# A change to a kernel

A Trainium2 kernel in raw Bass. Each change is traced through the code before it is run; then its result is given, and at the end why.

## The inputs

From the reference program:

~~~python
D_MODEL = 1024
BATCH = 1
SEQ = 512
DEPTH = 2
HEAD_DIM = 64
CONV_CH = D_MODEL // 4
CONV_WIDTH = 31
ATT_WIDTH = 3 * D_MODEL // 8
N_ATT_HEADS = ATT_WIDTH // HEAD_DIM
DILATION_PAIRS = ((128, 1), (512, 4), (2048, 16))
ATT_BLOCK = 128
ALIBI_MAX_EXP = 8.0
MASK_VALUE = -1e30
REC_WIDTH = 3 * D_MODEL // 8
REC_KEY_DIM = 64
REC_VAL_DIM = 64
N_REC_HEADS = REC_WIDTH // REC_VAL_DIM
REC_KEY_WIDTH = N_REC_HEADS * REC_KEY_DIM
REC_CHUNK = 64
F_TINY = 1e-30
MIX_WIDTH = CONV_CH + ATT_WIDTH + REC_WIDTH
IN_SPLITS = (CONV_CH, CONV_CH, ATT_WIDTH, ATT_WIDTH, ATT_WIDTH,
             REC_KEY_WIDTH, REC_KEY_WIDTH, REC_KEY_WIDTH, REC_WIDTH, REC_WIDTH)
IN_COLS = sum(IN_SPLITS)
D_FF = ((8 * D_MODEL // 3 + 127) // 128) * 128
FFN_CONV_WIDTH = 3
N_MOD = 6
EPS = 1e-6
BLOCK = 128
ROPE_THETA = 10000.0
A_HEADS = 8
IDX_HEADS = 4
IDX_DIM = 64
TOPK_MAX = 256
B_Q_HEADS = 8
B_KV_HEADS = 2
WINDOW = 128
C_HEADS = 8
A_WIDTH = A_HEADS * HEAD_DIM
def setup_inputs(seed=0):
    out = dict(first_inputs(seed))
    for name, value in second_inputs(seed + 1).items():
        if name != "x":
            out[name + "_2"] = value
    return out
def setup_inputs(seed=0):
    import zlib
    import numpy as np
    out = dict(_drawn_inputs(seed))
    spreads = {}
    factors = {'norm1_w': 3.764,
     'conv_a_b': 8.0,
     'ln_a_w': 7.316,
     'ln_a_b': 8.0,
     'lb_gamma': 4.841,
     'rec_norm_w': 6.353,
     'norm_g_2': 8.0,
     'b_ada_2': 7.24,
     'sinks_2': 8.0,
     'w_br_a_2': 3.764,
     'w_br_b_2': 3.755}
    for name, (base, spread) in spreads.items():
        noise = np.random.default_rng([zlib.crc32(name.encode()), seed]).standard_normal(out[name].shape)
        drawn = base * np.exp(spread * noise) if base else spread * noise
        out[name] = __import__('jax').numpy.asarray(drawn.astype(out[name].dtype))
    for name, factor in factors.items():
        out[name] = (out[name] * factor).astype(out[name].dtype)
    return out
~~~

## The kernel

This version passes the check below. Parts that the changes do not touch are left out, as marked.

~~~python
from contextlib import ExitStack
import numpy as np
import concourse.bass as bass
from concourse import mybir
F32 = mybir.dt.float32
F32R = mybir.dt.float32r
U8 = mybir.dt.uint8
ALU = mybir.AluOpType
ACT = mybir.ActivationFunctionType
S = 512
D = 1024
KD = 8
# ... lines 13 to 27 left out
C_ID, C_ONE, C_BLK, C_NTRI, C_NONE, C_CAUS, C_SWA, C_COS, C_SIN = (
    0, 128, 256, 384, 512, 640, 768, 1024, 1536)
C_W = 2048
# ... lines 31 to 45 left out
    def up(self, name, *events, by=1):
        if name not in self.sems:
            self.sems[name] = self.ctx.enter_context(self.nc.semaphore(name))
            self.n[name] = 0
        self.n[name] += by
        if not self.real:
            for event in events:
                self.table[event] = (self.sems[name], self.n[name])
        return self.sems[name], by
    def up16(self, name, *events):
        return self.up(name, *events, by=16)
    def at(self, *event):
        return self.table[event] if self.real else (None, 0)
    def last(self, name):
        return (self.sems[name], self.n[name]) if self.real and name in self.sems else (None, 0)
# ... lines 61 to 63 left out
    def wait_ge(self, sem, value):
        if sem is not None and value > self.seen.get(sem.name, 0):
            self.seen[sem.name] = value
            self.e.wait_ge(sem, value)
# ... lines 68 to 73 left out
class Memory:
    def __init__(self, nc, ctx):
        base = (nc.sbuf_base + 31) // 32 * 32
        top = nc.sbuf_usable_end // 32 * 32
        at = [base]
        def sb(name, shape, dt=F32):
            t = nc.alloc_sbuf_tensor_at(name, shape, dt, offset=at[0])
            at[0] += (int(np.prod(shape[1:])) * (1 if dt == U8 else 4) + 31) // 32 * 32
            assert at[0] <= top, (name, at[0] - top)
            return t
# ... lines 84 to 86 left out
        self.cst = cst = sb("cst", [128, C_W])
# ... lines 88 to 91 left out
        self.hl = sb("hl", [128, KD, S], F32R)
        self.raw = [sb(f"raw{i}", [128, 2048]) for i in range(NR)]
        self.wh = [sb(f"wh{i}", [128, 2048], F32R) for i in range(NS)]
        self.wl = [sb(f"wl{i}", [128, 2048], F32R) for i in range(NS)]
        self.mod1 = sb("mod1", [128, 96])
        self.mod2 = sb("mod2", [128, 48])
        self.cond = sb("cond", [128, 16])
        self.acoef = sb("acoef", [128, 8])
        self.lbt = sb("lbt", [128, 24])
        self.small = sb("small", [128, 64])
# ... lines 102 to 108 left out
        self.ident = self.cst_r[:, C_ID:C_ID + 128].bitcast(F32)
        self.ones = cst[:, C_ONE:C_ONE + 128]
        self.blk = cst[:, C_BLK:C_BLK + 128]
        self.caus = cst[:, C_CAUS:C_CAUS + 128]
# ... lines 113 to 118 stand in the diff
        self.stage = [sb(f"stage{i}", [128, 2048]) for i in range(8)]
        self.mst = sb("mstage", [128, 896])
        self.squares = sb("squares", [128, KD, S])
        at[0] = work
# ... lines 123 to 142 left out
        at[0] = work
# ... lines 144 to 147 left out
        self.end_sum, self.end_last, self.end_w = end[:, 0:512], end[:, 512:640], end[:, 640:648]
# ... lines 149 to 154 stand in the diff
        self.merged = nc.alloc_sbuf_tensor_at("merged", [128, 8, 512], F32, offset=at[0])
# ... lines 156 to 172 left out
        self.iq = sb("iq", [128, 2, 512])
        self.ik = sb("ik", [128, 512])
        then = at[0]
        at[0] = again
        self.bk = sb("bk", [128, 2, 512])
        self.bv = sb("bv", [128, 4, 128])
        at[0] = max(then, at[0])
# ... lines 180 to 184 left out
        self.stt2 = sb("stt2", [128, 16])
# ... lines 186 to 193 stand in the diff
        y, low = {"a": (self.aq, self.aq_r), "b": (self.bq, self.bq_r), "c": (self.cq, self.cq_r)}[nm]
# ... lines 195 to 211 left out
    def piece(self, where, p, x):
# ... lines 213 to 219 stand in the diff
    "iv": (("ACT", 0.4, True),), "g": (("ACT", 0.6, True), ("DVE", 0.7, True)), "qk": (("ACT", 0.6, True),),
    "a": (("ACT", 0.6, True), ("DVE", 0.9, True)), "rd": (("DVE", 1.2, True), ("PE", 1.8, True), ("ACT", 1.2, False)),
# ... lines 222 to 251 left out
class Order:
    def __init__(self, plan):
        self.plan, self.units, self.split, self.used = plan, [], 0, 0
        self.late, self.old = [], 0
        self.main_free, self.side_free, self.split_end = [0.0], [0.0], {}
        self.clock = {"PE": 0.0, "ACT": 0.0, "DVE": 0.0, "POOL": 0.0, "DMA": 0.0}
    def put(self, *unit):
        self.units.append(unit)
        if unit[0] == "banks":
            self.main_free, self.side_free = [0.0] * len(unit[1]), [0.0] * len(unit[2])
    def sums(self, n=None):
# ... lines 263 to 265 left out
    def split_one(self):
        if self.split >= len(self.plan):
# ... lines 268 to 277 stand in the diff
            self.run(("adap" if self.plan[j]["long"] else "ada", j))
            self.late.append(self.plan[j]["chunk"])
            return True
        if self.plan[j]["kind"] == "two":
# ... lines 282 to 288 stand in the diff
        self.used += 1
        fresh = list(self.late)
# ... lines 291 to 298 left out
    def run(self, unit, when=0.0):
        self.put(*unit)
        for _ in range(side_banks(unit)):
            when = max(when, self.side_free.pop(0))
        if unit[0] == "part":
            _, x, n, tile = unit
            if x == 0 or tile[0] == "a" and 2 * x == n:
                when = max(when, self.main_free.pop(0), self.split_end.get(tile[-1], 0.0))
        elif unit[0] in ("iw", "bvt"):
            when = max(when, self.main_free.pop(0))
        done = when
        for engine, us, counts in cost_of(unit):
            when = self.clock[engine] = max(self.clock[engine], when) + us
            if counts:
                done = when = when + 0.15
        self.side_free += [done] * side_banks(unit)
        if unit[0] in IN_MAIN_BANK:
            self.main_free += [done] * (2 if unit[0] == "a" else 1)
        if unit[0] == "split":
            self.split_end[unit[1]] = done
        return done
    def weave(self, mains, *sides, done=(), ahead=AHEAD, weight=WEIGHT, behind=0.0):
        self.clock = dict.fromkeys(self.clock, max(self.clock.values()))
        done, parts = {unit: self.clock["PE"] + behind for unit in done}, []
# ... lines 323 to 365 left out
SELAT = {1: 0, 2: 256, 3: 640}
# ... lines 367 to 411 left out
def tensor_program(e, X):
    M, up, at, go, plan = X.M, X.tally.up, X.tally.at, Go(e), X.plan
# ... lines 414 to 417 left out
    def take(pool, key):
        ids = pools[pool]
        b = ids[turn[pool] % len(ids)]
        turn[pool] += 1
        claim(b, key)
        return ps[b]
# ... lines 424 to 427 left out
        X.bank[key] = b
    def mm(o, a, b, start, stop):
        return e.matmul(o, a, b, start=start, stop=stop, skip_group_check=True)
# ... lines 431 to 452 left out
        wh, wl = chunk(j, x)
# ... lines 454 to 461 left out
    def early(tag, j, k0, k1):
        tiles_ = early_tiles(tag)
        for b, (key, _, _, _) in zip(EARLY_BANKS, tiles_):
# ... lines 465 to 467 left out
        go.wait_ge(*at("wl", j))
        for kk in range(k0, k1):
            go.wait_ge(*at("el", tag, kk))
            for b, (key, x, c0, n) in zip(banks_, tiles_):
                m = thrice(b[0:n, :], chunk(j, x), kk, c0, n, M.eh[:, kk, :], M.el[:, kk, :], kk == 0, kk == KD - 1)
                if kk == KD - 1:
                    m.then_inc(*up("pe_early", ("early", key), ("w_used", j)))
    def adasum(chunk_):
# ... lines 476 to 496 stand in the diff
            go.wait_ge(*at("square_sum", tag, k))
            mm(ps[7][:, :], M.ones, M.nrm[:, 0, :], True, True).then_inc(*up("pe_square", ("squared", tag, k)))
# ... lines 499 to 507 left out
    def square(tag, k):
# ... lines 509 to 654 left out
        raw = M.rawt[X.slot["bv", l]]
# ... lines 656 to 708 left out
    def index_scores(l, i, h):
# ... lines 710 to 713 left out
        mm(b[:, 0:n], M.iq[r, h // 2, 128 * i:128 * i + 128], M.ik[r, 0:n], True, True).then_inc(*up("pe_index", ("ts", l, i, h)))
    def banks(main, side):
# ... lines 716 to 722 stand in the diff
    for who in ("sv", "c0"):
        go.wait_ge(*at("loaded", who))
# ... lines 725 to 728 left out
        elif kind in parts:
            parts[kind](*rest_)
def scalar_program(e, X):
    M, up, at, last, go, plan = X.M, X.tally.up, X.tally.at, X.tally.last, Go(e), X.plan
# ... lines 733 to 735 left out
    def act(o, a, f, **k):
        return e.activation(o, a, f, **k)
    def bank(*key):
        return ps[X.bank.get(key, 0)]
# ... lines 740 to 744 left out
        X.slot[key] = n
# ... lines 746 to 749 left out
    def raw_slot(key, *events):
        n = raw_turn[0] % 2
        raw_turn[0] += 1
        X.slot[key] = n
        for event in raw_free[n]:
            go.wait_ge(*at(*event))
        raw_free[n] = list(events)
# ... lines 757 to 763 stand in the diff
        cc = M.vec("c", 0, 16)
        go.wait_ge(*at("small", "consts"))
        act(M.small[:, 0:16], cc, ACT.Sigmoid).then_inc(*up("act_start", ("cond_s",)))
        lnexp()
# ... lines 768 to 773 stand in the diff
        go.wait_ge(*at("raw", j))
        if p["split_before"] is not None:
            go.wait_ge(*at("w_used", p["split_before"]))
        for x, (c0, c1) in enumerate(M.split_parts(p)):
            act(M.wh[s][:, c0:c1], M.raw[p["slot"]][:, c0:c1], ACT.Copy).then_inc(*up("act_wh", ("wh", j, x)))
    def first_square(tag, k):
        go.wait_ge(*at("loaded", "x", k // 2))
        act(M.squares[:, k, :], M.xT[:, k, :], ACT.Square).then_inc(*up("act_square", ("square", tag, k)))
    def square(tag, k):
# ... lines 783 to 786 left out
    def inv_rms(tag):
        rr, sq, eps = M.rr[:, :], ("sq", tag), M.epsc
        if tag == ("m3", 0):
            sq, eps = ("sqw", ("fin", 0)), M.epsq
# ... lines 791 to 798 left out
    def modulate(tag, before, k0=0, k1=KD):
        tmps, shift = modulate_tmps(M, tag), shift_of(M, tag)
# ... lines 801 to 815 left out
        for o, (key, _, _, _) in enumerate(early_tiles(tag)):
# ... lines 817 to 918 left out
        n, two = 128 * len(keys_of(cfg, i)), of_pair(c, i)
# ... lines 920 to 929 left out
            go.wait_ge(*at("s3", *tile_before(cfg, l, c, i)))
# ... lines 931 to 955 left out
        for ch in (ch0, ch0 + 1):
# ... lines 957 to 971 left out
        dst, sc, name = (M.cq, 0.125, "q_c") if nm == "cq" else (M.ck, 1.0, "k_c")
# ... lines 973 to 975 left out
        dst, name = (M.cv, "v_c") if nm == "cv" else (M.av, "v_a")
# ... lines 977 to 999 left out
        raw = raw_slot(("bv", l), ("bvt", l))
# ... lines 1001 to 1007 left out
        raw = raw_slot(("gate", l, nm, c), ("gated", l, nm, c))
# ... lines 1009 to 1022 left out
        raw = M.ahead(nm, o)
# ... lines 1024 to 1054 left out
    def c_values(l, c, u):
        n, t0 = (256, 0) if u == 0 else (128, 128 * (u + 1))
        go.wait_ge(*at("c3", l, c, u))
        act(M.cq[:, c, t0:t0 + n], bank("c3", l, c, u)[:, 0:n], ACT.Copy).then_inc(
            *up("act_values", ("out", ("c3", l, c, u)), ("att", "c", l, c)))
    def index_scores(l, i, h):
        n = 128 * (i + 1)
        go.wait_ge(*at("ts", l, i, h))
        before = (l, i, h - 2) if h > 1 else (l, i - 1, h + 2) if i > 1 else None
# ... lines 1064 to 1070 stand in the diff
             "bkc": bk_copy, "bv": bv, "bvt": bv_turn, "gate": gate, "gs": mixer_split, "mg": merge_gate, "c1": c_scores, "ch": c_high, "c2": c_after, "c3": c_values,
             "ts": index_scores}
    e.dma_start(M.sv[:, :], X.T["sv"]).then_inc(*X.tally.up16("sv_in", ("loaded", "sv")))
    e.dma_start(M.cst[:, 0:256], X.T["cst"][:, 0:256]).then_inc(*X.tally.up16("c0_in", ("loaded", "c0")))
    for who in ("sv", "c0"):
        go.wait_ge(*at("loaded", who))
    for kind, *rest_ in X.order:
        if kind in parts:
# ... lines 1079 to 1090 left out
def shift_of(M, tag):
    what, l = tag
# ... lines 1093 to 1101 stand in the diff
    return shift_of(M, (what, l))
# ... lines 1103 to 1112 left out
def vector_program(e, X):
    M, up, at, last, go, plan = X.M, X.tally.up, X.tally.at, X.tally.last, Go(e), X.plan
    ps = M.ps
    acc_turn = {}
    def bank(*key):
        return ps[X.bank.get(key, 0)]
    def tt(o, a, b, op):
        return e.tensor_tensor(o, a, b, op)
# ... lines 1121 to 1153 left out
    def split(j):
        p = plan[j]
        s = p["split"]
        for x, (c0, c1) in enumerate(M.split_parts(p)):
# ... lines 1158 to 1160 left out
    def products(chunk_, v):
        acc = M.adaacc[X.acc[chunk_]]
        if X.acc_before[chunk_] is not None:
            go.wait_ge(*at("sums", X.acc_before[chunk_]))
        by = factors(M, at, go, chunk_)
        ts(acc[:, :], v[:, 0, :], by[:, 0:1], None, ALU.mult).then_inc(*up("dve_ada"))
        for k in range(1, KD):
# ... lines 1168 to 1212 stand in the diff
    def weigh_square(tag, k):
        w, weight = M.vec("fin", 0, KD), M.end_w
# ... lines 1215 to 1228 left out
    def square(tag, k):
# ... lines 1230 to 1243 left out
        which, m = {"m1": (1, 0), "m2": (1, 3), "m3": (2, 0)}[what]
        mod, c = (M.mod1, 48 * l + 8 * m) if which == 1 else (M.mod2, 24 * l)
# ... lines 1246 to 1249 left out
        which, m, _, scale = modulation(tag)
# ... lines 1251 to 1267 left out
        for key, _, _, _ in early_tiles(tag):
# ... lines 1269 to 1271 left out
    def modulate(tag, before, k0=0, k1=KD):
        shift = modulation(tag)[2]
# ... lines 1274 to 1290 left out
        src = M.mixed[k] if tag[0] == "o1" else M.merged[:, k, :]
# ... lines 1292 to 1370 left out
        T, blocks, once = totals(lv), [[2 * n, m], [1, n]], [[2, m], [0, n]]
# ... lines 1372 to 1421 left out
        two = of_pair(c, i)
# ... lines 1423 to 1429 left out
        two = of_pair(c, i)
# ... lines 1431 to 1438 left out
        two = of_pair(c, i)
# ... lines 1440 to 1459 left out
        mod, c = (M.mod1, 48 * l + 16) if which == 1 else (M.mod2, 24 * l + 16)
# ... lines 1461 to 1475 left out
        for ch in (ch0, ch0 + 1):
# ... lines 1477 to 1492 left out
    def final(tag, w, k0=0, k1=KD):
        go.wait_ge(*at("rr", tag))
        rr = M.fin_rr if w == "fin" else M.rr[:, :]
        for k in range(k0, k1):
            stt(M.xT[:, k, :], M.xT[:, k, :], M.vec(w, k), rr, ALU.mult, ALU.mult).then_inc(
                *up("dve_x", ("xf", ("m3", 0) if w == "fin" else "out", k)))
    def rest(l, nm, c):
# ... lines 1500 to 1505 stand in the diff
        tt(dst, dst, turned, ALU.add).then_inc(*up("dve_rope", ("roped", l, nm, c), (
            {"iq": "q_i", "aq": "q_a", "ak": "k_a", "bq": "q_b"}.get(nm, "k"), l, c)))
# ... lines 1508 to 1511 left out
    def gate(l, nm, c, j):
        y = M.mixer(nm, c)[0]
        raw = M.rawt[X.slot.get(("gate", l, nm, c), 0)][:, :]
# ... lines 1515 to 1523 left out
    def branch(l, nm, o, j):
        raw = M.ahead(nm, o)
        if raw is None:
            raw = M.rawt[X.slot.get(("mg", l, nm, o), 0)][:, :]
        go.wait_ge(*at("mg_tanh", l, nm, o))
        go.wait_ge(*at("main", ("br", l, nm, o)))
        dst = M.merged[:, o, :] if nm == "c" else raw
# ... lines 1531 to 1549 left out
    def top_rounds(l, i, r0, r1):
# ... lines 1551 to 1558 left out
            e.match_replace(sc, M.m8[:, :], sc, -3e38).then_inc(*up("dve_index"))
# ... lines 1560 to 1566 stand in the diff
             "c1": c_scores, "ts": index_scores, "tr": top_rounds}
    for who in ("sv", "c0"):
        go.wait_ge(*at("loaded", who))
    for kind, *rest_ in X.order:
        if kind in parts:
            parts[kind](*rest_)
def gpsimd_program(e, X):
    M, up, at, last, go, plan = X.M, X.tally.up, X.tally.at, X.tally.last, Go(e), X.plan
    def loaded():
        go.wait_ge(*at("loaded", "c1"))
    def bias(l, c):
        go.wait_ge(*(at("biased", "1", l, c - 1) if c else at("hl", ("m1", l), KD - 1)))
        for h in range(2):
            e.dma_start(M.Gb[h], X.T["gb"][2 * c + h, :, :]).then_inc(*X.tally.up16("bias_in", ("bias", l, c)))
    def rope(l, nm, c, c0, n, j):
        dst, r = rope_of(M, nm, c)
        go.wait_ge(*at("rope_raw", l, nm, c))
        if nm == "bk":
# ... lines 1585 to 1590 stand in the diff
        for b in range(2):
            low, high = sticks_rounded(M, c, u, b)
# ... lines 1593 to 1613 stand in the diff
            go.wait_ge(*at("strewn", j, h))
            e.tensor_tensor(v, v, weights, ALU.mult).then_inc(*up("pool_ada"))
            go.wait_ge(*last("pool_ada"))
            e.tensor_tensor(v[:, 0:2, :], v[:, 0:2, :], v[:, 2:4, :], ALU.add).then_inc(*up("pool_ada"))
            go.wait_ge(*last("pool_ada"))
            if h == 0:
                if X.acc_before[p["chunk"]] is not None:
                    go.wait_ge(*at("sums", X.acc_before[p["chunk"]]))
                e.tensor_tensor(acc[:, :], v[:, 0, :], v[:, 1, :], ALU.add).then_inc(*up("pool_ada"))
            else:
                e.tensor_tensor(v[:, 0, :], v[:, 0, :], v[:, 1, :], ALU.add).then_inc(*up("pool_ada"))
# ... lines 1625 to 1630 stand in the diff
        go.wait_ge(*at("weighed", l, i, 3))
        e.affine_select(out=M.sel[:, a0:a0 + 128], in_=M.sel[:, a0:a0 + 128], compare_op=ALU.is_ge, fill=-BIG, base=0,
                        pattern=[[-1, 128]], channel_multiplier=1).then_inc(*up("pool_index", ("index_masked", l, i)))
    def branch(l, nm, o, j):
        if nm != "c":
            go.wait_ge(*at("branched", l, nm, o))
            go.wait_ge(*at("merged", l, "c" if nm == "a" else "a", o))
            raw = M.ahead(nm, o)
# ... lines 1639 to 1645 stand in the diff
        if kind in parts:
            parts[kind](*rest_)
def sync_program(e, X):
    M, T, up16, at, go, plan = X.M, X.T, X.tally.up16, X.tally.at, Go(e), X.plan
# ... lines 1650 to 1668 stand in the diff
        n, r = X.slot.get(("rope", l, nm, c), 0), rope_of(M, nm, c)[1]
# ... lines 1670 to 1673 left out
        if turned_behind_c(l, nm):
            go.wait_ge(*at("main", ("br", l, "c", KD - 1)))
        for to in range(r.start, r.stop, 32):
            src = to + 32 if to % 64 == 0 else to - 32
            e.dma_start(M.t1s[n][to:to + 32, :], M.rawt[n][src:src + 32, :]).then_inc(*up16(f"turned_in{n}", ("rope_turned", l, nm, c)))
    xv = T["xT"].rearrange("(k p) s -> p k s", p=128)
    for k in range(0, KD, 2):
        e.dma_start(M.xT[:, k:k + 2, :], xv[:, k:k + 2, :]).then_inc(*up16(f"x_in{k}", ("loaded", "x", k // 2)))
    first(0, 2)
    loads, free = [(j, p) for j, p in enumerate(plan) if not p["strewn"]], {None}
    while loads and loads[0][1]["raw_before"] in free:
        load(*loads.pop(0))
# ... lines 1686 to 1696 stand in the diff
    for k in range(0, KD, 4):
        go.wait_ge(*at("xf", "out", k + 3))
# ... lines 1699 to 1715 stand in the diff
            if strewn and strewn["layer"] == layer:
                strewn["next"] = j
            p["first"] = not (strewn and strewn["layer"] == layer)
            strewn = p
# ... lines 1720 to 1733 left out
        if p["join"]:
            p["views"] = [(0, p["pieces"][0][0], width)]
        if p["kind"] == "two":
# ... lines 1737 to 1743 stand in the diff
    scores, rest, tiles = [], [], [(c, i) for c in range(n) for i in range(NT)]
# ... lines 1745 to 1747 left out
        after = first(c) + ([("gb", l, c)] if bias else [])
# ... lines 1749 to 1757 left out
           ("pair", 1), ("pair", 2), ("qk", 2), ("g", 0), ("g", 1), ("g", 2))]
# ... lines 1759 to 1773 stand in the diff
    o.put("loaded")
    for tile in z:
        o.put("part", 3, 4, tile)
# ... lines 1777 to 1794 left out
        before = [("rl", l, p - 1, 0)] if p else None
# ... lines 1796 to 1809 left out
    for kind, c in BLOCK1[l][1:]:
# ... lines 1811 to 1813 left out
        last = [("rl", l, p - 1, 8)] if p else []
# ... lines 1815 to 1827 left out
    rows = [(("row", ("o1", l), k), [after, ("g", l, 2)]) for k, after in
            ((5, ("g", l, 0)), (2, ("s3", "1", l, 0, 3)), (6, ("g", l, 1)), (3, ("s3", "1", l, 1, 3)), (0, ("ln4", l)),
             (1, ("ln4", l)), (4, ("s3", "1", l, 2, 3)), (7, ("rn", l, 2)))]
    o.weave(mains, rec, scores, att, conv, rows, done=done, behind=BEHIND if l else 0.0)
# ... lines 1832 to 1867 left out
def order_ffn(o, l):
    begun = order_early(o, ("m2", l), ("upg", l, 0), ("o1", l))
    late = []
    def settle(n=0):
        while len(late) > n:
# ... lines 1873 to 1878 stand in the diff
            for x in range(2):
                o.put("ge", l, ch + x)
            for x in range(2):
                o.put("uv", l, ch + x, j)
                settle()
                late.append(ch + x)
# ... lines 1885 to 1919 left out
def order_block2(o, l):
# ... lines 1921 to 1926 left out
    mains, late = [], [("rest", l, "iq", 0), ("rest", l, "iq", 1)]
# ... lines 1928 to 1930 left out
    def main(units, parts, key=None, after=None):
# ... lines 1932 to 1936 left out
    def tiles(units, parts, key, after=None):
        for n, unit in enumerate(units):
            main([unit], parts, None if n else key, None if n else after)
    def rope(nm, c, key, n=128, after=None):
        main([("rope", l, nm, c, 128 * (c % 2), n)], 4, key, after)
        late.append(("rest", l, nm, c))
    for chunk in BLOCK2[l][1:]:
# ... lines 1944 to 1948 left out
        elif nm in ("cv", "av"):
            tiles([("v2", l, nm, x, tb) for tb in range(NT)], 2, (nm, l, x))
        elif nm in ("aq", "ak", "bq"):
# ... lines 1952 to 1969 left out
                tiles([("br", l, nm[0], 2 * x + c) for c in range(2)], 2, (nm[0] + "br", l, x))
# ... lines 1971 to 1978 left out
    index, last = [], []
# ... lines 1980 to 1983 left out
    for cfg in "ab":
        first = [("tr", l, 3, 15, 16), wide, ("v2", l, "av", 1, 3)] if cfg == "a" else [("bkc", l), ("bvt", l), ("s3", "a", l, 3, 3)]
# ... lines 1986 to 1989 left out
def order_rows3(o, l):
    for k in range(KD):
# ... lines 1992 to 1998 stand in the diff
    for l in range(2):
# ... lines 2000 to 2007 left out
class Work:
    def __init__(self, nc, ctx, T, out):
        self.T, self.out = T, out
        self.tally = Tally(nc, ctx)
        self.M = Memory(nc, ctx)
        self.plan = prepared(make_plan(T))
        self.first = first_chunks(T)
# ... lines 2015 to 2021 stand in the diff
    with ExitStack() as ctx:
        X = Work(nc, ctx, T, out)
# ... lines 2024 to 2043 left out
def make_plan(T):
    plan = []
    def src(w, l, k0, k, c0, n):
        return k, n, w[l, k0 * 128:(k0 + k) * 128, c0:c0 + n].rearrange("(k p) n -> p k n", p=128)
    def add(key, *pieces, kind="two", join=False):
# ... lines 2049 to 2059 stand in the diff
        def g(c):
# ... lines 2061 to 2074 left out
        for kind, c in BLOCK1[l]:
# ... lines 2076 to 2078 left out
    def ffn(l):
        def up(c0, n):
            for ch in range(c0, c0 + n, 2):
                add(("upg", l, ch), (T["w_up"], l, 0, KD, 128 * ch, 256))
                add(("upv", l, ch), (T["w_up"], l, 0, KD, FF + 128 * ch, 256))
        def down(g, n):
            for c in range(4):
                add(("down", l, g, c), (T["w_down"], l, 8 * g, n, 256 * c, 256))
        up(0, 8)
        up(8, 8)
        down(0, 8)
        up(16, 6)
        down(1, 8)
        down(2, 6)
    def block2(l):
        w = T["w_in_2"]
        at = {"cq": CQ, "ck": CK, "cv": CV, "iq": IQ, "ik": IK, "aq": AQ, "ak": AK, "av": AV, "bq": BQ, "bkv": BK,
              "cg": CG, "ag": AG, "bg": BG, "cm": MC, "am": MA, "bm": MB}
        for chunk in BLOCK2[l]:
            nm, x = (chunk[:-1], int(chunk[-1])) if chunk[-1].isdigit() else (chunk, 0)
            if nm[1] == "n":
                add((nm[0] + "m", l, x), (w, l, 0, KD, at[nm[0] + "m"] + 256 * x, 256))
            elif nm[1] != "p":
                add((nm, l) + ((x,) if chunk != nm else ()), (w, l, 0, KD, at[nm] + 256 * x, 68 if nm == "ik" else 256))
            if nm[1] in ("m", "p"):
                add((nm[0] + "br", l, x), (T[f"w_br_{nm[0]}_2"], l, 0, 4, 256 * x, 256))
        for c in range(4):
            add(("out", 2, l, c), (T["w_out_2"], l, 0, KD, 256 * c, 256))
    def shift(what, l):
        if what == "m1":
            return [(("shift", what, l), (T["w_in"], l, 0, KD, 2048, 128), (T["w_in"], l, 0, KD, 2432, 128))]
        return [(("shift", what, l), (T["w_up"], l, 0, KD, 0, 256) if what == "m2" else (T["w_in_2"], l, 0, KD, IQ, 256))]
    for weights, extra, skip, n in (
# ... lines 2112 to 2119 stand in the diff
    return plan
# ... lines 2121 to 2141 left out
    mult = (ad <= 64).astype(int) + ((d % 4 == 0) & (ad <= 256)) + ((d % 16 == 0) & (ad <= 1024))
# ... lines 2143 to 2148 left out
_BIGS = ["w_ada", "w_in", "w_out", "w_up", "w_down", "w_ada_2", "w_in_2", "w_br_a_2", "w_br_b_2", "w_br_c_2", "w_out_2"]
def kernel(**inputs):
    import numpy as _np
    import concourse.bacc as _bacc
# ... lines 2153 to 2159 stand in the diff
    gam = x["lb_gamma"].reshape(2, 2, 3, 128)
    parts = [columns(x["c"]), columns(x["c_2"]), columns(x["b_ada"]), columns(x["b_ada_2"]), columns(x["norm1_w"]),
# ... lines 2162 to 2170 left out
    T = {n: nc.dram_tensor("in_" + n, a.shape, _mybir.dt.from_np(a.dtype), kind="ExternalInput").ap() for n, a in arrays.items()}
# ... lines 2172 to 2175 left out
~~~

## The check

Each version is built for the chip and then run in the instruction-level simulator with its race detector on. The run must end, and the outputs must be finite and agree with the reference within bounds. A version can fail by a data race, a semaphore race, a deadlock, NaN or inf, wrong values, a read of memory that it has not written, or a refusal by the build. The simulator fills memory that was never written with NaN and refuses most reads of bytes that still belong to an earlier tile. The race detector takes semaphore waits and drains, with what follows from them, as order. Queue order serves between TensorE's matmuls and transposes, except in the row-tile case below; on another engine it does not order a compute instruction's write after an earlier compute instruction's read, whatever the distance. It also counts as data races, when nothing orders them, two engines on one PSUM bank and 32-partition quadrant, reads included; two matmuls from different row tiles of one tiling mode into one bank and quadrant; and two Pool instructions in which different Q7 cores both read or both write the same 16 partitions, the cores being counted from each operand's start partition. A wait on an engine's compute instruction covers its earlier compute instructions. Most reads of SBUF or PSUM bytes last written under another tensor's name are refused, padding included.

## Change 1, to the kernel above

~~~diff
--- before.py
+++ after.py
@@ -113,6 +113,7 @@
         self.swab = self.cst_r[:, C_SWA:C_SWA + 256].bitcast(F32)
         self.cos = cst[:, C_COS:C_COS + 512]
         self.sin = cst[:, C_SIN:C_SIN + 512]
+        self.across = [cst[:, C_COS:C_COS + 1024]]
         self.epsc = self.small[:, 60:61]
         self.onec = self.small[:, 61:62]
         self.epsq = self.small[:, 62:63]
@@ -149,6 +150,7 @@
         self.ug = [sb(f"ug{i}", [128, 512]) for i in range(4)]
         self.uv = [sb(f"uv{i}", [128, 512]) for i in range(3)]
         self.strewn = [sb(f"strewn{i}", [128, 4, 256])[:, :, :] for i in range(2)]
+        self.across.append(sb("across2", [128, 1024])[:, :])
         at[0] = work
         self.cq_r = rounded("cq_r", [128, 4, 512], at[0])
         self.cq = sb("cq", [128, 4, 512])
@@ -186,8 +188,6 @@
     def shifted(self, tag):
         c = 34 + 4 * ("m1", "m2", "m3").index(tag[0]) + 2 * tag[1]
         return self.small[:, c:c + 2]
-    def turned(self, chunk_):
-        return chunk_[0] != 1 or chunk_[1] > 0 or chunk_[2] > 3
     def vec(self, name, i, n=1):
         return self.sv[:, SV_AT[name] + i:SV_AT[name] + i + n]
     def mixer(self, nm, c):
@@ -213,7 +213,7 @@
         off, k, n = p["views"][x]
         return where[:, off:off + k * n].rearrange("p (k n) -> p k n", k=k)
 COST = {
-    "part": (("PE", 1.38, True),), "split": (("ACT", 1.9, True), ("DVE", 2.3, True)), "ada": (("DVE", 4.0, True),), "adap": (("POOL", 10.0, True),),
+    "part": (("PE", 1.38, True),), "split": (("ACT", 1.9, True), ("DVE", 2.3, True)), "ada": (("DVE", 4.0, True),), "adat": (("DVE", 2.6, True),), "adas": (("DVE", 2.6, True),), "adap": (("POOL", 10.0, True),),
     "adasum": (("PE", 0.25, True), ("DVE", 0.2, True)),
     "z": (("ACT", 0.6, True),), "q": (("ACT", 0.6, True), ("DVE", 0.7, True)), "zs": (("ACT", 2.2, True), ("DVE", 2.5, True)),
     "ra": (("ACT", 2.4, True),),
@@ -268,10 +268,10 @@
             return False
         j = self.split
         self.split += 1
+        if self.plan[j]["kind"] == "adat":
+            self.run(("adas" if self.plan[j]["strewn"] else "adat", j))
+            return True
         if self.plan[j]["kind"] == "ada":
-            if self.plan[j]["chunk"][0] == "shift":
-                assert not any(c[0] != "shift" and c[2] in ((12, 13, 14, 15) if self.plan[j]["chunk"][1] == "m2" else (0, 1, 2, 3))
-                               for c in self.late)
             if len(self.late) > 1:
                 self.run(("adasum", self.late.pop(0)))
                 self.old = max(self.old - 1, 0)
@@ -282,7 +282,7 @@
             self.run(("split", j))
         return False
     def use(self, key, alone=False):
-        while self.plan[self.used]["kind"] == "ada":
+        while self.plan[self.used]["kind"] != "two":
             self.used += 1
         j = self.used
         assert self.plan[j]["key"] == key, (self.plan[j]["key"], key)
@@ -476,21 +476,21 @@
         b = take("side", ("ada", chunk_))
         acc = M.adaacc[X.acc[chunk_]]
         go.wait_ge(*at("acc", chunk_))
-        if M.turned(chunk_):
-            go.wait_ge(*at("rounded"))
-            e.transpose(b[:, 0:128], acc[:, 0:128], M.ident)
-            e.transpose(b[:, 128:256], acc[:, 128:256], M.ident).then_inc(*up("pe_ada", ("sums", chunk_)))
-            return
-        mm(b[:, 0:1], acc[:, 0:128], M.ones[:, 0:1], True, True)
-        mm(b[:, 1:2], acc[:, 128:256], M.ones[:, 0:1], True, True).then_inc(*up("pe_ada", ("sums", chunk_)))
-    def ada_quick(n):
-        chunk_, v = X.first[n]["chunk"], M.stage[n][:, :].rearrange("p (k n) -> p k n", k=KD)
-        b = take("side", ("ada", chunk_))
-        go.wait_ge(*at("stage", n))
-        go.wait_ge(*at("small", "cond"))
-        for k in range(KD):
-            m = mm(b[:, 0:256], M.cond[:, k:k + 1].broadcast_to([128, 128]), v[:, k, :], k == 0, k == KD - 1)
-        m.then_inc(*up("pe_ada", ("sums", chunk_)))
+        go.wait_ge(*at("rounded"))
+        e.transpose(b[:, 0:128], acc[:, 0:128], M.ident)
+        e.transpose(b[:, 128:256], acc[:, 128:256], M.ident).then_inc(*up("pe_ada", ("sums", chunk_)))
+    def spread(which):
+        for h in range(2):
+            b = take("side", ("cb", which, h))
+            go.wait_ge(*at("small", "cond"))
+            go.wait_ge(*at("loaded", "c0"))
+            if which == 2:
+                go.wait_ge(*at("rounded"))
+            for k in range(4):
+                c = 8 * (which - 1) + 4 * h + k
+                m = mm(b[:, 128 * k:128 * k + 128], M.cond[:, c:c + 1].broadcast_to([128, 128]),
+                       M.cst[:, C_ID:C_ID + 128] if which == 1 else M.ident, True, True)
+            m.then_inc(*up("pe_ada", ("spread", which, h)))
     def first_square(tag, k):
         if k == KD - 1:
             claim(7, ("sq", tag))
@@ -716,7 +716,7 @@
         pools["main"], pools["side"] = list(main), list(side)
     tiles = {"z": z, "q": q, "iv": iv, "g": g, "qk": qk, "a": a, "cqk": cqk, "v2": v2, "rope": rope, "bv": bv, "gate": gate,
              "mg": merge_gate, "br": branch}
-    parts = {"early": early, "adasum": adasum, "adaq": ada_quick, "adaqp": ada_quick, "sq": square, "sqf": first_square, "rd": rec_diagonal, "rl": rec_level, "ro": rec_out, "rn": rec_norm,
+    parts = {"early": early, "adasum": adasum, "cb": spread, "sq": square, "sqf": first_square, "rd": rec_diagonal, "rl": rec_level, "ro": rec_out, "rn": rec_norm,
              "ln1": ln_mean, "ln2": ln_var, "s1": scores, "s2": turn_scores, "s3": values, "out": out, "ug": up_gate,
              "uv": up_value, "down": down, "iw": iw, "bvt": bv_turn, "c1": c_scores, "c2": c_after,
              "c3": c_values, "ts": index_scores, "banks": banks}
@@ -757,7 +757,6 @@
         return M.rawt[n][:, :]
     def loaded():
         go.wait_ge(*at("loaded", "c1"))
-        go.wait_ge(*at("mods", (1, 0, 7)))
         for o, n in ((C_ID, 128), (C_NTRI, 256), (C_SWA, 256)):
             act(M.cst_r[:, o:o + n], M.cst[:, o:o + n], ACT.Copy).then_inc(*up("act_consts", ("rounded",)))
     def start():
@@ -768,6 +767,13 @@
         go.wait_ge(*at("small", "lb_in"))
         act(M.small[:, 22:28], M.small[:, 22:28], ACT.Exp)
         act(M.small[:, 28:34], M.small[:, 28:34], ACT.Exp).then_inc(*up("act_start", ("lb_exp",)))
+    def spread(which):
+        if which == 2:
+            go.wait_ge(*at("hl", ("m2", 1), KD - 1))
+        for h in range(2):
+            go.wait_ge(*at("spread", which, h))
+            act(M.across[which - 1][:, 512 * h:512 * h + 512], bank("cb", which, h)[:, :], ACT.Copy).then_inc(
+                *up("act_across", ("out", ("cb", which, h)), ("cond_row", which)))
     def split(j):
         p = plan[j]
         s = p["split"]
@@ -1064,7 +1070,7 @@
         go.wait_ge(*(at("weighed", *before) if before else at("hl", ("m3", 1), KD - 1) if l else at("rr", ("fin", 0))))
         act(M.nrm[:, h % 2, 0:n], bank("ts", l, i, h)[:, 0:n], ACT.Relu).then_inc(
             *up("act_index", ("out", ("ts", l, i, h)), ("relu", l, i, h)))
-    parts = {"start": start, "loaded": loaded, "split": split, "sq": square, "sqf": first_square, "mod": modulate, "rms": inv_rms, "row": row,
+    parts = {"cb": spread, "start": start, "loaded": loaded, "split": split, "sq": square, "sqf": first_square, "mod": modulate, "rms": inv_rms, "row": row,
              "er": early_row, "em": early_mend, "z": z, "q": q, "iv": iv, "g": g, "qk": qk, "a": a, "zs": gates, "rd": rec_diagonal, "rl": rec_level, "ra": rec_across, "ro": rec_out,
              "rn": rec_norm, "ln1": ln_mean, "ln2": ln_var, "ln3": ln_gate, "sx": exponents, "s2": turn_scores, "s3": values,
              "lnexp": out_begins, "ug": up_gate, "ge": gelu, "uv": up_value, "fs": up_split, "cqk": cqk, "v2": v2, "rope": rope, "ikc": ik_copy,
@@ -1093,9 +1099,6 @@
     return (M.mod1[:, 48 * l:48 * l + 8] if what == "m1" else M.mod1[:, 48 * l + 24:48 * l + 32] if what == "m2"
             else M.mod2[:, 24 * l:24 * l + 8])
 def factors(M, at, go, chunk):
-    if chunk[0] != "shift":
-        go.wait_ge(*at("small", "cond"))
-        return M.cond[:, 0:8] if chunk[0] == 1 else M.cond[:, 8:16]
     what, l = chunk[1:]
     for j in range(4):
         go.wait_ge(*at("mods", (2 if what == "m3" else 1, l, 12 + j if what == "m2" else j)))
@@ -1168,45 +1171,37 @@
             go.wait_ge(*last("dve_ada"))
             stt(acc[:, :], v[:, k, :], by[:, k:k + 1], acc[:, :], ALU.mult, ALU.add).then_inc(
                 *up("dve_ada", *[("acc", chunk_)] if k == KD - 1 else []))
+    def along(chunk_, h, rows):
+        which, l, j = chunk_
+        dst, bias, per = (M.mod1, "bada", 48) if which == 1 else (M.mod2, "bada2", 24)
+        col = l * per + 2 * j + h
+        go.wait_ge(*at("cond_row", which))
+        return e.tensor_tensor_reduce(rows, rows, M.across[which - 1], 1.0, M.vec(bias, col), ALU.mult, ALU.add, dst[:, col:col + 1])
     def ada_first(n):
         chunk_ = X.first[n]["chunk"]
         go.wait_ge(*at("stage", n))
-        products(chunk_, M.stage[n][:, :].rearrange("p (k n) -> p k n", k=KD))
+        for h in range(2):
+            along(chunk_, h, M.stage[n][:, 1024 * h:1024 * h + 1024]).then_inc(*up("dve_mod", ("mods", chunk_)))
+    def ada_rows(j):
+        p = plan[j]
+        go.wait_ge(*at("raw", j))
+        for h in range(2):
+            along(p["chunk"], h, M.raw[p["slot"]][:, 1024 * h:1024 * h + 1024]).then_inc(*up("dve_mod", ("mods", p["chunk"])))
+    def ada_strewn(j):
+        p = plan[j]
+        for h in range(2):
+            go.wait_ge(*at("strewn", j, h))
+            along(p["chunk"], h, M.strewn[h].rearrange("p k n -> p (k n)")).then_inc(
+                *up("dve_mod", ("strewn_read", j, h), ("mods", p["chunk"])))
     def ada(j):
         p = plan[j]
         go.wait_ge(*at("raw", j))
         products(p["chunk"], M.piece(M.raw[p["slot"]], p, 0))
     def adasum(chunk_):
-        which, l, j = chunk_
         turned = bank("ada", chunk_)[:, 0:256].rearrange("p (x t) -> p x t", x=2)
         go.wait_ge(*at("sums", chunk_))
-        if which == "shift":
-            e.tensor_reduce(M.shifted(chunk_[1:]), turned, mybir.AxisListType.X, ALU.add).then_inc(
-                *up("dve_mod", ("out", ("ada", chunk_)), ("mods", chunk_)))
-            return
-        dst, bias, per = (M.mod1, "bada", 48) if which == 1 else (M.mod2, "bada2", 24)
-        col = l * per + 2 * j
-        if M.turned(chunk_):
-            summed = bank("ada", chunk_)[:, 256:258]
-            e.tensor_reduce(summed, turned, mybir.AxisListType.X, ALU.add).then_inc(*up("dve_mod"))
-            go.wait_ge(*last("dve_mod"))
-            tt(dst[:, col:col + 2], summed, M.vec(bias, col, 2), ALU.add).then_inc(
-                *up("dve_mod", ("out", ("ada", chunk_)), ("mods", chunk_)))
-            return
-        tt(dst[:, col:col + 2], bank("ada", chunk_)[:, 0:2], M.vec(bias, col, 2), ALU.add).then_inc(
+        e.tensor_reduce(M.shifted(chunk_[1:]), turned, mybir.AxisListType.X, ALU.add).then_inc(
             *up("dve_mod", ("out", ("ada", chunk_)), ("mods", chunk_)))
-    def ada_quick(n):
-        chunk_ = X.first[n]["chunk"]
-        b = bank("ada", chunk_)
-        sums, own = (b[:, c:c + 256].rearrange("p (x t) -> p x t", x=2) for c in (0, 256))
-        dst, bias = M.mod1[:, 2 * chunk_[2]:2 * chunk_[2] + 2], M.vec("bada", 2 * chunk_[2], 2)
-        go.wait_ge(*at("sums", chunk_))
-        tt(own, sums, M.cst[:, C_ID:C_ID + 128].rearrange("p (x t) -> p x t", x=1).broadcast_to([128, 2, 128]), ALU.mult).then_inc(
-            *up("dve_mod"))
-        go.wait_ge(*last("dve_mod"))
-        e.tensor_reduce(dst, own, mybir.AxisListType.X, ALU.add).then_inc(*up("dve_mod", ("out", ("ada", chunk_))))
-        go.wait_ge(*last("dve_mod"))
-        tt(dst, dst, bias, ALU.add).then_inc(*up("dve_mod", ("mods", chunk_)))
     def mods(which, l, m):
         for j in range(4 * m, 4 * m + 4):
             go.wait_ge(*at("mods", (which, l, j)))
@@ -1500,6 +1495,7 @@
         dst, r = rope_of(M, nm, c)
         turned = M.t1s[X.slot.get(("rope", l, nm, c), 0)][r, :]
         go.wait_ge(*at("rope_turned", l, nm, c))
+        go.wait_ge(*at("loaded", "turns"))
         tt(turned, turned, M.sin[r, :], ALU.mult).then_inc(*up("dve_rope"))
         go.wait_ge(*last("dve_rope"))
         go.wait_ge(*at("rope_cos", l, nm, c))
@@ -1560,7 +1556,7 @@
         if r1 == 16:
             go.wait_ge(*last("dve_index"))
             ts(sc, sc, -2e38, -8 * BIG, ALU.is_gt, ALU.mult).then_inc(*up("dve_index", ("sel", l, i)))
-    parts = {"start": start, "loaded": loaded, "split": split, "ada0": ada_first, "adaq": ada_quick, "adaqm": ada_quick, "ada": ada, "adasum": adasum, "sq": square, "sqf": first_square,
+    parts = {"start": start, "loaded": loaded, "split": split, "ada0": ada_first, "adat": ada_rows, "adas": ada_strewn, "ada": ada, "adasum": adasum, "sq": square, "sqf": first_square,
              "es": early_scale, "er": early_row, "ed": early_mend, "mod": modulate, "row": row, "q": q, "g": g, "a": a, "cv": conv, "ln1": ln_mean, "ln3": ln_scale, "ln4": ln_out,
              "zs": gates, "rd": rec_diagonal, "rl": rec_level, "rn": rec_norm, "s1": scores, "sx": exponents, "sn": normalize, "out": out, "ug": up_gate,
              "uv": up_value, "fs": up_split, "down": down, "final": final, "rest": rest, "iw": iw, "gate": gate, "gs": mixer_split, "br": branch,
@@ -1585,6 +1581,7 @@
             go.wait_ge(*at("ts", l, 3, 3))
         if nm == "bq" and l == 0:
             go.wait_ge(*at("xf", ("m3", 0), KD - 1))
+        go.wait_ge(*at("loaded", "turns"))
         e.tensor_tensor(dst, M.rawt[X.slot.get(("rope", l, nm, c), 0)][r, :], M.cos[r, :], ALU.mult).then_inc(
             *up("pool_rope", ("rope_cos", l, nm, c)))
     def c_low(l, c, u):
@@ -1593,21 +1590,36 @@
             go.wait_ge(*at("c_high", l, c, u, b))
             e.tensor_tensor(low, sticks(M, c, u, b)[0], high.bitcast(F32), ALU.subtract).then_inc(*up("pool_c", ("c_low", l, c, u)))
     def ada_load(j, h):
-        go.wait_ge(*last("pool_ada"))
-        c = 0
-        for src in plan[j]["srcs"]:
-            n = src.shape[-1]
-            e.dma_start(M.strewn[h][:, :, c:c + n], src[:, 4 * h:4 * h + 4, :]).then_inc(
-                *X.tally.up16(f"strewn_in{h}", ("strewn", j, h)))
-            c += n
+        p, c = plan[j], 0
+        for src in p["srcs"]:
+            if p["kind"] == "adat":
+                e.dma_start(M.strewn[h].rearrange("p k n -> p (k n)"), src[:, h, :]).then_inc(
+                    *X.tally.up16(f"strewn_in{h}", ("strewn", j, h)))
+            else:
+                n = src.shape[-1]
+                e.dma_start(M.strewn[h][:, :, c:c + n], src[:, 4 * h:4 * h + 4, :]).then_inc(
+                    *X.tally.up16(f"strewn_in{h}", ("strewn", j, h)))
+                c += n
+    def ada_begins(p, j):
+        if p["first"]:
+            go.wait_ge(*at("s3", "1", p["layer"], 2, 3))
+            for h in range(2):
+                ada_load(j, h)
+    def ada_strewn(j):
+        p = plan[j]
+        ada_begins(p, j)
+        for h in range(2):
+            if p["next"] is not None:
+                go.wait_ge(*at("strewn_read", j, h))
+                ada_load(p["next"], h)
+        if p["chunk"] == (1, 1, 23):
+            go.wait_ge(*at("mods", p["chunk"]))
+            e.dma_start(M.cst[:, C_COS:C_W], X.T["cst"][:, C_COS:C_W]).then_inc(*X.tally.up16("turns_in", ("loaded", "turns")))
     def ada(j):
         p = plan[j]
         acc = M.adaacc[X.acc[p["chunk"]]]
         by = factors(M, at, go, p["chunk"])
-        if p["first"]:
-            go.wait_ge(*at("s3", "1", p["layer"], 2, 3))
-            for h in range(2):
-                ada_load(j, h)
+        ada_begins(p, j)
         for h in range(2):
             v = M.strewn[h]
             weights = by[:, 4 * h:4 * h + 4].rearrange("p (k n) -> p k n", n=1).broadcast_to([128, 4, 256])
@@ -1625,6 +1637,7 @@
                 go.wait_ge(*last("pool_ada"))
                 e.tensor_tensor(acc[:, :], acc[:, :], v[:, 0, :], ALU.add).then_inc(*up("pool_ada", ("acc", p["chunk"])))
             if p["next"] is not None:
+                go.wait_ge(*last("pool_ada"))
                 ada_load(p["next"], h)
     def index_mask(l, i):
         a0 = SELAT[i] + 128 * i
@@ -1639,7 +1652,7 @@
             if raw is None:
                 raw = M.rawt[X.slot.get(("mg", l, nm, o), 0)][:, :]
             e.tensor_tensor(M.merged[:, o, :], M.merged[:, o, :], raw, ALU.add).then_inc(*up("pool_merge", ("merged", l, nm, o)))
-    parts = {"loaded": loaded, "adap": ada, "gb": bias, "rope": rope, "ch": c_low, "tm": index_mask, "br": branch}
+    parts = {"loaded": loaded, "adap": ada, "adas": ada_strewn, "gb": bias, "rope": rope, "ch": c_low, "tm": index_mask, "br": branch}
     for who in ("sv", "c0"):
         go.wait_ge(*at("loaded", who))
     for kind, *rest_ in X.order:
@@ -1650,19 +1663,19 @@
     turned_free = [None, None]
     def first(n0, n1):
         for n in range(n0, n1):
-            e.dma_start(M.stage[n][:, :].rearrange("p (k n) -> p k n", k=KD), X.first[n]["src"]).then_inc(
+            e.dma_start(M.stage[n][:, :].rearrange("p (k n) -> p k n", k=2), X.first[n]["src"]).then_inc(
                 *up16(f"stage_in{n}", ("stage", n)))
     def load(j, p):
         if j == 2:
             first(2, len(X.first))
         if j == 3:
-            e.dma_start(M.cst[:, 256:C_W], T["cst"][:, 256:C_W]).then_inc(*up16("c1_in", ("loaded", "c1")))
+            e.dma_start(M.cst[:, 256:C_COS], T["cst"][:, 256:C_COS]).then_inc(*up16("c1_in", ("loaded", "c1")))
             e.dma_start(M.mst[:, :], T["msk"]).then_inc(*up16("m_in", ("loaded", "m")))
         i = p["slot"]
         if p["raw_before"] is not None:
             before = plan[p["raw_before"]]
             go.wait_ge(*(at("acc", before["chunk"]) if before["kind"] == "ada" else
-                         at("wl", p["raw_before"])))
+                         at("mods", before["chunk"]) if before["kind"] == "adat" else at("wl", p["raw_before"])))
         for view, src in zip(p["loads"], p["srcs"]):
             e.dma_start(view(M.raw[i]), src).then_inc(*up16(f"raw_in{i}", ("raw", j)))
     def rope(l, nm, c):
@@ -1686,11 +1699,11 @@
     for n, (kind, *rest_) in enumerate(X.order):
         if kind == "rope":
             rope(*rest_[:3])
-        elif kind in ("split", "ada", "adap"):
+        elif kind in ("split", "ada", "adat"):
             free.add(rest_[-1])
         if kind == "split" and X.order[n + 1][:1] == ("em",) and X.order[n + 1][1][0] == "m3":
             continue
-        if kind in ("split", "ada", "adap") or kind == "rope" and rest_[1:3] == ["iq", 1]:
+        if kind in ("split", "ada", "adat") or kind == "rope" and rest_[1:3] == ["iq", 1]:
             while loads and loads[0][1]["raw_before"] in free:
                 load(*loads.pop(0))
     ov = X.out.rearrange("(k p) s -> p k s", p=128)
@@ -1699,17 +1712,17 @@
         e.dma_start(ov[:, k:k + 4, :], M.xT[:, k:k + 4, :]).then_inc(*up16("out_stored", ("stored",)))
     go.wait_ge(*at("stored"))
 def first_chunks(T):
-    return [{"chunk": (1, 0, j), "src": T["w_ada"][0, :, 256 * j:256 * j + 256].rearrange("(k p) n -> p k n", p=128)}
+    return [{"chunk": (1, 0, j), "src": T["w_ada"][0, 256 * j:256 * j + 256, :].rearrange("(h p) k -> p h k", p=128)}
             for x in range(4) for j in (4 + x, x)]
 def prepared(plan):
     last_in = [None] * NS
     splits = 0
     raw_in, layer, long_, strewn = [None] * NR, None, False, None
     for j, p in enumerate(plan):
-        if p["kind"] != "ada":
+        if p["kind"] == "two":
             was, long_ = long_, p["key"][0] in ("upg", "upv", "down")
             layer = p["key"][1] if long_ and not was else layer
-        p["long"], p["strewn"] = long_, long_ and p["kind"] == "ada"
+        p["long"], p["strewn"] = long_, long_ and p["kind"] != "two"
         p["halved"] = p["key"][0] in ("am", "bm", "cm")
         if p["strewn"]:
             p["layer"], p["next"] = layer, None
@@ -1737,7 +1750,7 @@
             s = p["split"] = splits % NS
             p["split_before"], last_in[s] = last_in[s], j
             splits += 1
-        if p["kind"] == "ada":
+        if p["kind"] != "two":
             p["chunk"] = p["key"]
     return plan
 def head_steps(cfg, l, n, first, bias=False):
@@ -1759,15 +1772,14 @@
 def order_first_pair(o):
     tag, z, q = ("m1", 0), [], None
     for x in range(4):
+        o.put("ada0", 2 * x)
         o.put("ada0", 2 * x + 1)
-        o.put("adaq" if x else "adaqm", 2 * x)
         if x:
             for tile in z + [q]:
                 o.put("part", x - 1, 4, tile)
         if x == 0:
             j = o.use(("z", 0, 0), True)
             z, q = [("z", 0, 0, 0, j), ("z", 0, 0, 1, j)], ("q", 0, 0, j + 1)
-        o.put("adasum", (1, 0, x))
         o.put("mod", tag, None, 2 * x, 2 * x + 2)
         if x == 0:
             o.split_one()
@@ -1873,6 +1885,8 @@
             o.put("fs", l, late.pop(0))
     def up(c0, n):
         for ch in range(c0, c0 + n, 2):
+            if l and ch == 2:
+                o.put("cb", 2)
             o.put("ug", l, ch, o.use(("upg", l, ch)) if ch else begun)
             settle()
             j = o.use(("upv", l, ch))
@@ -1992,7 +2006,7 @@
         o.put("row", ("o3", l), k)
 def make_order(o, first):
     o.put("start")
-    o.put("adaqp", 0)
+    o.put("cb", 1)
     for k in range(KD):
         o.put("sqf", ("m1", 0), k)
     o.put("rms", ("m1", 0))
@@ -2015,7 +2029,7 @@
         self.order = make_order(Order(self.plan), self.first)
         self.bank, self.slot = {}, {}
         self.acc, self.acc_before = {}, {}
-        chunks = [p["chunk"] for p in self.first[1::2]] + [p["chunk"] for p in self.plan if p["kind"] == "ada"]
+        chunks = [p["chunk"] for p in self.plan if p["kind"] == "ada"]
         for n, c in enumerate(chunks):
             self.acc[c], self.acc_before[c] = n % 2, chunks[n - 2] if n > 1 else None
 def build(nc, T, out):
@@ -2049,11 +2063,14 @@
         plan.append({"kind": kind, "key": key, "pieces": [src(*p) for p in pieces], "join": join})
     def ada(which, l, ms):
         w = T["w_ada"] if which == 1 else T["w_ada_2"]
-        return [((which, l, j), (w, l, 0, KD, 256 * j, 256)) for m in ms for j in range(4 * m, 4 * m + 4)]
+        return [((which, l, j), w[l, 256 * j:256 * j + 256, :].rearrange("(h p) k -> p h k", p=128)) for m in ms for j in range(4 * m, 4 * m + 4)]
     def strew(extra, first, n):
         for i, (key, *pieces) in enumerate(extra):
             at = min(first + (i + 1) * n // len(extra) + i, len(plan))
-            plan.insert(at, {"kind": "ada", "key": key, "pieces": [src(*p) for p in pieces], "join": len(pieces) > 1})
+            if key[0] == "shift":
+                plan.insert(at, {"kind": "ada", "key": key, "pieces": [src(*p) for p in pieces], "join": len(pieces) > 1})
+            else:
+                plan.insert(at, {"kind": "adat", "key": key, "pieces": [(2, D, pieces[0])], "join": False})
     def block1(l):
         w = T["w_in"]
         p3 = lambda o, p: (w, l, 0, KD, 1664 + 384 * o + 128 * p, 128)
@@ -2112,8 +2129,8 @@
             (lambda: block1(0), ada(1, 0, (4, 3, 2)) + shift("m2", 0), 2, 12),
             (lambda: ffn(0), ada(1, 0, (5,)) + ada(1, 1, (1, 0, 2, 4)) + shift("m1", 1) + ada(1, 1, (3,)), 0, 32),
             (lambda: block1(1), shift("m2", 1), 2, 2),
-            (lambda: ffn(1), ada(1, 1, (5,)) + ada(2, 0, (1, 0, 2)) + shift("m3", 0), 0, 32),
-            (lambda: block2(0), ada(2, 1, (1, 0, 2)) + shift("m3", 1), 3, 12), (lambda: block2(1), [], 0, 0)):
+            (lambda: ffn(1), ada(1, 1, (5,)) + ada(2, 0, (1, 0)) + shift("m3", 0) + ada(2, 0, (2,)) + ada(2, 1, (1, 0, 2)), 0, 32),
+            (lambda: block2(0), shift("m3", 1), 3, 1), (lambda: block2(1), [], 0, 0)):
         at = len(plan)
         weights()
         strew(extra, at + skip, n)
@@ -2153,7 +2170,7 @@
     from concourse import mybir as _mybir
     from concourse.bass_utils import run_bass_kernel_spmd as _run
     x = {k: _np.asarray(v) for k, v in inputs.items()}
-    arrays = {n: _np.ascontiguousarray(x[n]) for n in _BIGS}
+    arrays = {n: _np.ascontiguousarray(_np.swapaxes(x[n], 1, 2) if n in ("w_ada", "w_ada_2") else x[n]) for n in _BIGS}
     arrays["xT"] = _np.ascontiguousarray(x["x"][0].T)
     cw = _np.moveaxis(x["conv_a_w"].reshape(2, CW, 2, 128), 1, 2)
     cf = _np.moveaxis(x["conv_f_w"].reshape(2, 3, 44, 128), 1, 2)
~~~

### Trace

1. The hunks in order.
- Memory: `across[0]` = cst columns 1024:2048; `across2` [128,1024] F32 (4 KiB per partition) after `strewn`; `turned` removed.
- COST and `split_one`: a new kind "adat", issued as "adat" or "adas"; an ordering assert removed; `use` skips every kind but "two".
- PE: `adasum` always transposes; `ada_quick` gives way to `spread`, side banks ("cb", which, h).
- ACT: `loaded` drops its wait on mods (1,0,7); `spread` copies PSUM into `across`.
- `factors`: shift chunks only.
- DVE: `along` by `tensor_tensor_reduce`; `ada_first`, `ada_rows`, `ada_strewn`; `rest` waits on "turns".
- Pool: rope waits on "turns"; `ada_load` has two forms; `ada_strewn` also issues the cos/sin load.
- Sync: stage view k=2; c1 load stops at C_COS; raw reuse waits on "mods"; "adap" no longer triggers loads.
- Orders, plan, `acc` list, and the host transpose of w_ada and w_ada_2.

2. Numbers of `spread`. lhsT is cond column c broadcast to 128 columns, rhs the identity, so out[m,n] = cond[n,c] on every partition. For which=1, h=0, k=0..3: c=0..3 into columns 0:512 of one bank, 2 KiB. For which=2, h=1, k=3: c=15. Each matmul has start True; do the later starts spoil the earlier columns? The Trainium skill (PSUM) says the first-matmul flag clears bits, not data, and nothing accumulates here. `across` column 512h+128k+p thus holds entry (4h+k)*128+p, the natural order.

3. Does the weight match? The host swaps axes 1 and 2, so for w_ada w[l] is [6D, D]. `"(h p) k -> p h k"` on rows 256j..256j+255 puts output 256j+128h+p on partition p with 1024 contiguous inputs. `col = l * per + 2 * j + h`: for (1,1,23), h=1, 48+46+1=95, the last column of mod1; for (2,1,11), 24+22+1=47, the last of mod2. A stage, raw or two strewn halves hold 2048 or 2x1024 values. These agree.

4. `along` operands: rows and across in SBUF, both from partition 0, so one quadrant; bias is a [128,1] SBUF scalar; the accumulator goes to SBUF. Product times 1.0, summed with the bias as start. Writing rows onto rows is elementwise at the same addresses. The Trainium skill does not say whether this instruction's form is accepted by the build; its operands break no stated rule.

5. Events: both halves increment and name ("mods", chunk). `self.table[event] = ...` keeps the later count, so a wait covers both. Raw reuse waits `at("mods", before["chunk"])`, covering the DVE reads and in-place writes. For strewn, ("strewn_read", j, h) precedes `ada_load(p["next"], h)`.

6. cst columns 1024:2048: ACT writes them (cond_row 1), DVE reads them, then Pool's DMA overwrites. Is any which=1 chunk read after that? The plan ends which=1 with `ada(1, 1, (5,))`, j=20..23; DVE handles chunks in plan order, and Pool waits mods (1,1,23). A wait on DVE covers earlier reads, and ACT's write precedes through cond_row. The readers `M.cos` and `M.sin` in rope and rest both gained a "turns" wait. The c1 load no longer touches these bytes. Closed.

7. `across2` in the shared work area. ACT writes only after hl ("m2",1) k=7, which follows block 1 of layer 1. Its last reader is e28 (2,1,11), inserted at ffn index 32+28=60 of 34+29=63 entries, so it is issued before the FFN ends. Block 2 writers come behind DVE's later down and norm work, as they do for `strewn`. The layout lines left out do not show the neighbours or the top; 4 KiB is small growth.

8. Could DVE meet a which=2 chunk before `o.put("cb", 2)`? That would hang: DVE would wait on cond_row 2 while ACT waits on DVE for ug/uv work. FFN plan: upg0, e0, upv0, e1, upg2, e2, upv2, e3=(1,1,23), upg4, e4=(2,0,4), upv4. The put comes after use of upv0 and before use of upg2. e4 is issued on the way to splitting upv4, the sixth weight. With a look-ahead of up to three weights, upv4 is reached only at use of upg2 or later. NS and the look-ahead limit in `use` are left out; no printed line shows an earlier issue.

9. Strewn chains. First trip: `ada_begins` waits s3 of the layer, loads both halves. In layer 1 that load overwrites bytes that DVE read as strewn chunks in ffn(0), and Pool made no wait for the last one (next None). Is it ordered? s3 of layer 1 needs layer 1's hl, made from residual and modulation work that DVE issues after those chunks; closed. At a mixed link adas→shift, Pool waits strewn_read; shift→adas, it waits `last("pool_ada")` before loading and DVE waits "strewn".

10. Shift chunks need four mods each: m2/0 after (1,0) m=3; m1/1 after (1,1) m=0; m2/1 after ffn(0)'s m=3; m3/0 after (2,0) m=0; m3/1 after (2,1) in ffn(1). All precede. The acc list now has five shifts over two buffers; the third waits sums of the first, on DVE or Pool alike. Their transposes wait "rounded", issued within the first pair. adat no longer pops `late`, yet shifts that closed a list were already flushed by `use` or `sums`.

11. Start: "cb" 1 takes side banks where adaqp took one. If both takes hit one bank, PE waits for ACT's copy of h=0, which needs nothing later. The removed ACT wait on mods (1,0,7): its loaded constants are ordered by "c0" and "c1" and cst_r is written by ACT only; the placement of cst_r is left out. Sync dropping "adap" loses nothing, since strewn entries hold no raw slot.

12. Weighing. No printed line gives a certain fault. The riskiest new access is DVE's read of `across2`, closed by `go.wait_ge(*at("cond_row", which))` provided cb 2 precedes e4, which the plan order supports. Residual risks are that hang, an overlap in hidden layout, and the builder's view of the new instruction. The forecast is a pass.

Verdict before the run: it passes the check (chance of passing: 72 in 100).

### Result

The version passed the check. It also gave the right result on a Trainium2 chip.

## Why change 1 passed

A near version read memory that it had not written, or went out of bounds:

~~~text
RuntimeError: Attempt to read data for sbuf tensor cst_50 (id: 7) accessed memory that's potentially conflicting with
  - cst_r_49 (line 85, 
~~~

From that version to this one:

~~~diff
--- before.py
+++ after.py
@@ -489,5 +489,6 @@
             for k in range(4):
                 c = 8 * (which - 1) + 4 * h + k
-                m = mm(b[:, 128 * k:128 * k + 128], M.cond[:, c:c + 1].broadcast_to([128, 128]), M.cst[:, C_ID:C_ID + 128], True, True)
+                m = mm(b[:, 128 * k:128 * k + 128], M.cond[:, c:c + 1].broadcast_to([128, 128]),
+                       M.cst[:, C_ID:C_ID + 128] if which == 1 else M.ident, True, True)
             m.then_inc(*up("pe_ada", ("spread", which, h)))
     def first_square(tag, k):
~~~

The place that could most easily break is the second `spread`. `loaded` on ScalarE writes `M.cst_r[:, o:o + n]` from `M.cst[:, o:o + n]` for `(C_ID, 128)`, and the near version's message says that `cst` and `cst_r` potentially conflict in memory. After that copy the identity's bytes belong to `cst_r`. The near version gave both spreads `M.cst[:, C_ID:C_ID + 128]`, and its read of `cst` was refused. The message names no instruction; the two versions differ only in the operand that `spread(2)` reads, and the change of that operand removed the refusal, so `spread(2)` is the reader.

This version reads `M.cst[:, C_ID:C_ID + 128] if which == 1 else M.ident`, where `M.ident` is `cst_r` bitcast to F32, after `go.wait_ge(*at("rounded"))`. The first spread may still read `cst`: `o.put("cb", 1)` stands early in `make_order`, and ScalarE's `spread(1)` waits on `("spread", which, h)`. If `loaded` follows it in the order, as the pass indicates, the overwrite comes after that read, even without the removed wait on `mods` (1, 0, 7).

The deciding rule is the check's: most reads of SBUF or PSUM bytes last written under another tensor's name are refused, and so was this matmul operand's. The overlap comes from the message; the allocation lines are left out. Whether the near version would err on a chip is not run.

The trace in hindsight. The step that should have decided it is 2, which says "rhs the identity" and does not separate the two names that the code chooses between. Step 11 came near, but left it at "the placement of cst_r is left out", although `M.ident` and the copy in `loaded` are printed. Step 12 called `across2` the riskiest access instead.

Recounted and right: 29 extras and 63 entries in ffn(1), columns 95 and 47, five shift chunks. Steps 7, 8, 10 and 11 rested in part on left-out lines: the layout, the look-ahead limit, `sums` and the placement of `cst_r`. The pass settles the doubts of steps 4, 7 and 8: the build accepts `tensor_tensor_reduce`, no refused overlap arises at `across2`, and `cb` 2 does not hang.

To carry over. When a change adds a read of a constant that another engine rewrites in place under a second tensor name, check for each read whether it comes before or after that rewrite, and that it uses the name then current.
